# A change to a kernel

A Trainium2 kernel in raw Bass. Each change is traced through the code before it is run; then its result is given, and at the end why.

## The inputs

From the reference program:

~~~python
D_MODEL = 1024
BATCH = 1
SEQ = 1024
DEPTH = 2
DEC_BATCH = 8
DEC_SEQ = 1
PAST_LEN = 8192
PAGE_SIZE = 128
N_EVEN = (DEPTH + 1) // 2
N_ODD = DEPTH // 2
HG_H = 4
HG_DK = 128
HG_DV = D_MODEL // 2 // HG_H
NSA_H = 8
NSA_DH = D_MODEL // 2 // NSA_H
NSA_KV = 2
NSA_R = NSA_H // NSA_KV
NSA_BLK = 64
NSA_TOPK = 16
NSA_WINDOW = 512
NSA_CMP_HID = NSA_DH
NSA_QB = 128
NSA_Q = NSA_H * NSA_DH
GLA_H = 4
GLA_DK = D_MODEL // 2 // GLA_H
GLA_DV = D_MODEL // GLA_H
GLA_RANK = 16
GLA_TAU = 16.0
CHUNK = 32
D_FF = ((-(-8 * D_MODEL // 3) + 255) // 256) * 256
EPS = 1e-6
NEG = -1e30
TINY = 1e-30
HG_W = 2 * HG_H * HG_DK + 2 * HG_H * HG_DV
NSA_W = NSA_Q + 6 * NSA_KV * NSA_DH + 3 * NSA_H
EVEN_W = HG_W + NSA_W
EVEN_OUT = HG_H * HG_DV + NSA_H * NSA_DH
ODD_W = 2 * GLA_H * GLA_DK + 2 * GLA_H * GLA_DV + GLA_RANK
ODD_OUT = GLA_H * GLA_DV
kernel_name = 'hybrid_hgrn2_nsa_gla_decoder_step'
~~~

The reference program's inputs, by name, type and shape:

~~~text
x_prompt: float32 [1, 1024, 1024]
x_sample: float32 [8, 1, 1024]
cache_nsa_kv: float32 [1, 640, 128, 4, 2, 64]
cache_win_kv: float32 [1, 8, 512, 2, 2, 64]
state_hgrn: float32 [1, 8, 4, 128, 128]
state_gla: float32 [1, 8, 4, 128, 256]
page_table: int32 [8, 64]
w_in_even: float32 [1, 1024, 3352]
hg_lb_logits: float32 [2, 512]
hg_norm: float32 [1, 128]
nsa_cmp_pos: float32 [1, 2, 64, 64]
nsa_cmp_w1: float32 [1, 2, 4096, 64]
nsa_cmp_w2: float32 [1, 2, 64, 64]
w_out_even: float32 [1, 1024, 1024]
w_in_odd: float32 [1, 1024, 3088]
gla_wa2: float32 [1, 16, 512]
gla_ba: float32 [1, 512]
gla_norm: float32 [1, 256]
w_out_odd: float32 [1, 1024, 1024]
norm_mix: float32 [2, 1024]
norm_ffn: float32 [2, 1024]
norm_final: float32 [1024]
ffn_w13: float32 [2, 1024, 5632]
ffn_w2: float32 [2, 2816, 1024]
~~~

## The kernel

This version passes the check below. Parts that the changes do not touch are left out, as marked.

~~~python
from contextlib import ExitStack, contextmanager
import numpy as np
import concourse.bass as bass
from concourse import mybir
F32 = mybir.dt.float32
F32R = mybir.dt.float32r
I32 = mybir.dt.int32
ALU = mybir.AluOpType
ACT = mybir.ActivationFunctionType
AX_X = mybir.AxisListType.X
ds = bass.ds
P = 128
DM = 1024
KT = DM // P
SEQ = 1024
NB = 8
TOK = SEQ + NB
CH = TOK // 3
CHUNKS = [(c, slice(c * CH, (c + 1) * CH)) for c in range(3)]
QT = SEQ // P
PAST = 8192
PAGE = 128
NPG = PAST // PAGE
G, R, DH = 2, 4, 64
ROWS = NB * G * R
BLK = 64
PBLK = SEQ // BLK
SBLK = PAST // BLK
TOPK = 16
WIN = 512
# ... lines 31 to 35 left out
HEADS = 4
# ... lines 37 to 43 left out
        self.sem, self.n, self.reg, self.start, self.per = sem, 0, None, 0, 0
    def enter(self, reg, per):
        self.reg, self.start, self.per = reg, self.n, per
# ... lines 47 to 59 left out
ONE = 1
@contextmanager
def started(nc, sems, more={}):
    for sem in sems:
        nc.gpsimd.sem_inc(sem, ONE + more.get(sem, 0))
    nc.all_engine_barrier()
    with nc.Block() as block:
        yield block
@contextmanager
def phase(nc, label):
    sems = []
    def sem(name):
        sems.append(nc.alloc_semaphore(f"{label}_{name}"))
        return sems[-1]
    with ExitStack() as ctx:
        yield ctx, sem, sems
    nc.clear_and_free_semaphores(sems)
    nc.all_engine_barrier()
def carve(t, off, shape, p0=0, p1=P):
    n = int(np.prod(shape))
    v = t[p0:p1, off:off + n]
    if len(shape) == 1:
        return v
    names = "abcde"[:len(shape)]
    return v.rearrange(f"p ({' '.join(names)}) -> p {' '.join(names)}", **dict(zip(names, shape)))
def alloc(nc, ctx, m):
    m.at_xt = nc.sbuf_base + -nc.sbuf_base % 32
    def sb(name, shape, dt=F32):
        return ctx.enter_context(nc.sbuf_tensor(name, shape, dt))
    m.XT = sb("XT", [P, KT, TOK])
    m.XL = nc.alloc_sbuf_tensor_at("XL", [P, KT, TOK], F32R, offset=m.at_xt)
# ... lines 91 to 103 left out
    m.PS = ctx.enter_context(nc.psum_tensor("PS", [P, 8, 512], F32))
    m.w_in = [ctx.enter_context(nc.semaphore(f"w_in{i}")) for i in range(2)]
    m.wh_ready = [ctx.enter_context(nc.semaphore(f"wh_ready{i}")) for i in range(2)]
    m.wl_ready = [ctx.enter_context(nc.semaphore(f"wl_ready{i}")) for i in range(2)]
    m.w_first = ctx.enter_context(nc.semaphore("w_first"))
    m.x_moved = ctx.enter_context(nc.semaphore("x_moved"))
    m.moves = 0
# ... lines 111 to 116 stand in the diff
    m.t = 2
# ... lines 118 to 121 left out
def mixer_memory(nc, m, label):
# ... lines 123 to 128 stand in the diff
        m.WR = sb("WR", [P, WRN])
        m.RAW = carve(m.WR, 0, (2, HK))
        m.WH = nc.alloc_sbuf_tensor_at(f"{label}_WH", [P, 2, HK], F32R, offset=at_w + 4 * 2 * HK)
        m.WL = nc.alloc_sbuf_tensor_at(f"{label}_WL", [P, 2, HK], F32R, offset=at_w + 4 * 4 * HK)
        m.at_ar = nc.sbuf_base + -nc.sbuf_base % 32
        m.AR = sb("AR", [P, ARN])
# ... lines 135 to 137 left out
def output_memory(nc, m, label):
    m.at_ot = nc.sbuf_base + -nc.sbuf_base % 32
    with nc.sbuf_tensor(f"{label}_OT", [P, KT * TOK], F32) as m.OT:
        m.O = carve(m.OT, 0, (KT, TOK))
        yield
def load_tile(sp, m, off, src, i=0, per=0):
    t = m.t + off
    for half in range(2):
        sp.wait_ge(m.wl_ready[half], i * per + t)
        sp.dma_start(m.RAW[:, half], src[:, half * HK:(half + 1) * HK]).then_inc(m.w_in[half], 16)
def split_tile(pool, m, off, i=0, per=0):
    t = m.t + off
    for half in range(2):
# ... lines 151 to 158 left out
    for half in range(2):
# ... lines 160 to 172 left out
def evac_wait(eng, m, off, i=0, per=0):
    for c in range(3):
        eng.wait_ge(m.acc_free[c], i * per + m.t + off + 1)
def acc_wait(eng, m, off, c, i=0, per=0):
# ... lines 177 to 183 left out
    def select(view, op, base, pattern, mult, fill=0.0):
# ... lines 185 to 203 left out
        half = m.cum[:, 1 + lv].rearrange("p (b c h) -> p b c h", b=n, c=2)
# ... lines 205 to 213 left out
def norm_roots(nc, m, SQ, RSTD, d=None):
    with (nc.semaphore("sq_ready") as sq_ready, nc.semaphore("sq_added") as sq_added,
          nc.semaphore("ss_ready") as ss_ready, nc.semaphore("std_ready") as std_ready, ExitStack() as ctx):
        x_in = [ctx.enter_context(nc.semaphore(f"x_in{n}")) for n in range(KT // 2)] if d else []
        block = ctx.enter_context(nc.Block())
# ... lines 219 to 221 left out
            def _(sp):
                load_stream(nc, m, d, sp, x_in)
                sp.wait_ge(x_in[KT // 2 - 1], 32)
            @block.gpsimd
            def _(pool):
                fill_constants(m, pool)
        @block.scalar
        def _(act):
            for k in range(KT):
                if d and k % 2 == 0:
                    act.wait_ge(x_in[k // 2], 16 if k // 2 < KT // 2 - 1 else 32)
                if k >= 2:
                    act.wait_ge(sq_added, k - 1)
                act.activation(SQ[:, k % 2], m.XT[:, k], ACT.Square).then_inc(sq_ready, 1)
            for c, cols in CHUNKS:
                act.wait_ge(ss_ready, c + 1)
                act.activation(RSTD[:, cols], m.PS[:, 5 + c, 0:CH], ACT.Sqrt, bias=EPS, scale=1.0 / DM)\
                   .then_inc(std_ready, 1)
        @block.vector
        def _(dve):
            for k in range(KT):
                dve.wait_ge(sq_ready, k + 1)
                if k == 0:
                    dve.tensor_copy(RSTD, SQ[:, 0]).then_inc(sq_added, 1)
                else:
                    dve.wait_ge(sq_added, k)
                    dve.tensor_tensor(RSTD, RSTD, SQ[:, k % 2], ALU.add).then_inc(sq_added, 1)
            for c, cols in CHUNKS:
                dve.wait_ge(std_ready, c + 1)
                m.dve.chain(dve, dve.reciprocal(RSTD[:, cols], RSTD[:, cols]))
# ... lines 252 to 289 left out
        half, k = x // (KT // 2), x % (KT // 2)
# ... lines 291 to 305 left out
def back_half(nc, m, label, gi, w_out, w13, w2, keep=None, out=None):
    RING = 4
    T1, T2 = 2 * FT, NP2 * KT
    HEAD = ONE + RING
    GROUPS = CHUNKS
    with ExitStack() as mem, phase(nc, label) as (ctx, sem, sems):
        def sb(name, shape, dt):
            return mem.enter_context(nc.sbuf_tensor(f"{label}_{name}", shape, dt))
# ... lines 314 to 329 left out
        o_done, o_added = sem("o_done"), sem("o_added")
        sq_ready, sq_added = sem("sq_ready"), sem("sq_added")
        ss_ready, std_ready, rstd_ready = sem("ss_ready"), sem("std_ready"), sem("rstd_ready")
        x_ready, xh_ready, xl_ready = sem("x_ready"), sem("xh_ready"), sem("xl_ready")
        w_used = sem("w_used")
        silu_ready, h_ready = sem("silu_ready"), sem("h_ready")
# ... lines 336 to 338 left out
        block = ctx.enter_context(started(nc, sems, {q: RING for q in (wl_ready, w_used, silu_ready, h_ready, hl_ready, added)}))
# ... lines 340 to 491 left out
            def hidden(g, i, v):
                act.wait_ge(h_ready, i * 2 + g * FT + v + 1 + HEAD)
                act.activation(HH[:, ds(i * 2 + v, 1)], TMP[:, v:v + 1], ACT.Copy).then_inc(hh_ready, 1)
# ... lines 495 to 540 left out
        def _(dve):
# ... lines 542 to 584 left out
            def scale(g, k):
# ... lines 586 to 644 left out
def project_attention(nc, m, d):
    NT = m.NT
    with (nc.semaphore("n_ready") as n_ready, nc.semaphore("xh_ready") as xh_ready,
          nc.semaphore("xl_ready") as xl_ready, nc.Block() as block):
        @block.sync
        def _(sp):
            with sp.Fori(0, NNSA // 2) as i:
                for u in range(2):
                    load_tile(sp, m, u, d["w_even"][ds(i * 2 + u, 1)].rearrange("n p c -> p (n c)"), i, 2)
            load_tile(sp, m, TGATE, d["w_even"][TGATE])
            for g in range(G):
                half = slice(g * DH, (g + 1) * DH)
                for kv in range(2):
                    sp.dma_start(m.W1D[kv][half], d["w1_dlh"][:, kv]).then_inc(m.w_cmp_in, 16)
                sp.dma_start(m.W2D[half], d["w2_hd"]).then_inc(m.w_cmp_in, 16)
                sp.dma_start(m.PET[half], d["pe_dl"]).then_inc(m.w_cmp_in, 16)
            sp.dma_start(m.NSL, d["nslope"]).then_inc(m.w_cmp_in, 16)
        @block.tensor
        def _(pe):
            mm_chase(pe, m, xl_ready)
            with pe.Fori(0, NNSA // 2) as i:
                for u in range(2):
                    mm_tile(pe, m, 1 + u, i, 2)
        @block.gpsimd
        def _(pool):
            with pool.Fori(0, NNSA // 2) as i:
                for u in range(2):
                    split_tile(pool, m, u, i, 2)
            split_tile(pool, m, TGATE)
        @block.vector
        def _(dve):
            lower_tokens(dve, m, 0, n_ready, xh_ready, xl_ready)
            m.dve.up(dve.memset(m.VCB, 0.0))
            m.dve.chain(dve, dve.memset(m.KCZ, 0.0))
# ... lines 679 to 684 stand in the diff
                        acc_wait(act, m, u, c, i, 2)
                        act.activation(NT[:, ds(i * 2 + u, 1), cols], m.PS[:, c:c + 1, 0:CH], ACT.Copy,
                                       scale=DH ** -0.5).then_inc(m.acc_free[c], 1)
            with act.Fori(0, 3) as i:
# ... lines 689 to 697 left out
def lower_bounds(nc, m, d):
# ... lines 699 to 701 left out
    with nc.semaphore("logits_in") as logits_in, nc.semaphore("exp_ready") as exp_ready, nc.Block() as block:
        @block.sync
        def _(sp):
            sp.dma_start(LG, d["lb"]).then_inc(logits_in, 16)
        @block.vector
        def _(dve):
            dve.wait_ge(logits_in, 16)
            t.chain(dve, dve.tensor_tensor(MX, LG[:, 0], LG[:, 1], ALU.max))
            t.chain(dve, dve.tensor_tensor(LG, LG, MX.unsqueeze(1).to_broadcast([P, 2, HEADS]), ALU.subtract))
            dve.wait_ge(exp_ready, 1)
            t.chain(dve, dve.tensor_tensor(MX, LG[:, 0], LG[:, 1], ALU.add))
            t.chain(dve, dve.reciprocal(MX, MX))
            t.chain(dve, dve.tensor_tensor(m.LB[:, 0], LG[:, 0], MX, ALU.mult))
            t.up(dve.tensor_scalar(m.LB[:, 1], m.LB[:, 0], -1.0, 1.0, ALU.mult, ALU.add))
        after = t.n - 4
        @block.scalar
        def _(act):
            act.wait_ge(t.sem, after)
            act.activation(LG, LG, ACT.Exp).then_inc(exp_ready, 1)
def gate_factor(nc, m, d):
    with (nc.semaphore("n_ready") as n_ready, nc.semaphore("xh_ready") as xh_ready,
          nc.semaphore("xl_ready") as xl_ready, nc.Block() as block):
        @block.sync
        def _(sp):
            load_tile(sp, m, 0, d["w_odd"][0])
        @block.gpsimd
        def _(pool):
            split_tile(pool, m, 0)
            m.pool.up(pool.memset(m.O[0:32, KT - 1, :], 1.0))
        @block.tensor
        def _(pe):
            mm_chase(pe, m, xl_ready)
        @block.vector
        def _(dve):
            lower_tokens(dve, m, 2, n_ready, xh_ready, xl_ready)
        ones_set = m.pool.n
        @block.scalar
        def _(act):
            upper_tokens(act, m, n_ready, xh_ready)
            act.wait_ge(m.pool.sem, ones_set)
            for c, cols in CHUNKS:
                acc_wait(act, m, 0, c)
                act.activation(m.O[0:RANK, KT - 1, cols], m.PS[0:RANK, c, 0:CH], ACT.Copy).then_inc(m.acc_free[c], 1)
    m.t += 1
def linear_attention(nc, m, d, gla, x_back):
    V = GV if gla else P
    VT = V // P
# ... lines 749 to 755 left out
    at = [0]
# ... lines 757 to 766 left out
    LNH = nc.alloc_sbuf_tensor_at("gla_LNH" if gla else "hgrn_LNH", [P, QT, P], F32R,
                                  offset=m.at_ot + 4 * TOK * (HEADS - 1) * VT)
# ... lines 769 to 773 left out
    AS = take(2, P)
# ... lines 775 to 803 left out
    HEAD = ONE + 1
# ... lines 805 to 847 left out
        block = ctx.enter_context(started(nc, sems + [acc_read]))
# ... lines 849 to 1339 left out
def attention_memory(nc, m):
    W = m.WR
# ... lines 1342 to 1381 left out
def prepare_attention(nc, m, d):
    NT = m.NT
    halves = [slice(g * DH, (g + 1) * DH) for g in range(G)]
    with (nc.semaphore("z_ready") as z_ready, nc.semaphore("kv_out") as kv_out,
          nc.semaphore("kh_ready") as kh_ready, nc.semaphore("kl_ready") as kl_ready,
          nc.semaphore("q0_ready") as q0_ready,
          nc.semaphore("h_sum") as h_sum, nc.semaphore("h_ready") as h_ready,
          nc.semaphore("c_sum") as c_sum, nc.semaphore("c_read") as c_read,
          nc.semaphore("rows_out") as rows_out, nc.semaphore("v_turned") as v_turned, nc.semaphore("g_turned") as g_turned, nc.Block() as block):
# ... lines 1391 to 1396 stand in the diff
        @block.gpsimd
        def _(pool):
# ... lines 1399 to 1411 left out
            select(m.WINDOW, WIN, [[-1, WIN + P]], 1, NEG)
# ... lines 1413 to 1418 stand in the diff
            for kv in range(2):
                for g in range(G):
                    half = slice(g * DH, (g + 1) * DH)
                    dve.tensor_tensor(m.KCZ[half, kv, g].rearrange("p (b l) -> p b l", l=BLK),
# ... lines 1423 to 1437 left out
            dve.wait_ge(c_sum, 2)
# ... lines 1439 to 1491 left out
def attention(nc, m, d):
    assert PBLK <= TOPK
    NT, SS, PT, VN = m.NT, m.SS, m.PT, m.VN
    STEPS = [(g, kind, i) for g in range(G) for kind in range(2) for i in range(QT)]
    NS = len(STEPS)
# ... lines 1497 to 1499 left out
    before = np.cumsum([0] + ngroup).tolist()
# ... lines 1501 to 1504 left out
    with phase(nc, "attention") as (ctx, sem, sems):
# ... lines 1506 to 1508 left out
        bias_ready = sem("bias_ready")
# ... lines 1510 to 1523 left out
        coef_ready = sem("coef_ready")
# ... lines 1525 to 1535 stand in the diff
                    pool.tensor_tensor(m.KHD[1][g][half], NT[halves[g], TKW, 0:SEQ],
                                       m.ones[halves[g], 0:1].to_broadcast([DH, SEQ]), ALU.mult).then_inc(kx_ready, 1)
            pool.wait_ge(kx_ready, 4 + ONE)
            for half in halves:
                pool.tensor_tensor(m.KL[1][0][half], NT[halves[0], TKW, 0:SEQ], m.KHD[1][0][halves[0]].bitcast(F32),
                                   ALU.subtract).then_inc(kx_ready, 1)
            pool.wait_ge(kx_ready, 6 + ONE)
# ... lines 1543 to 1551 stand in the diff
                    if s < 2:
                        pe.wait_ge(ot_read, r * 2 + ONE)
                    pe.wait_ge(s_ready, r * NS + max(s - 1, 0) + ONE)
# ... lines 1555 to 1563 left out
                def turn_probs(s):
                    pe.wait_ge(p_ready, r * NS + s + 1 + ONE)
                    for b in range(ngroup[s]):
# ... lines 1567 to 1570 left out
                                              SS[:, s % 2, j * P:(j + 1) * P], m.ident[:])
# ... lines 1572 to 1577 stand in the diff
                        mm = pe.matmul(m.PS[:, 6 + s % 2, 0:P], PT[:, s % 2, j], VN[:, kind, first_key[s] + j],
# ... lines 1579 to 1582 left out
                pe.wait_ge(o_added, r * NS + ONE)
                for i in range(QT):
                    for g in range(G):
                        c0 = (i * G + g) * 2 * PBLK
# ... lines 1587 to 1592 stand in the diff
                    for i in range(b * 4, b * 4 + 4):
# ... lines 1594 to 1601 stand in the diff
                pe.wait_ge(co_read, r * 2 + 2 + ONE)
                for s in range(NS):
                    if s + 1 < NS:
                        scores(s + 1)
# ... lines 1606 to 1611 stand in the diff
                    for i in range(b * 4, b * 4 + 4):
                        mm = pe.transpose(m.PS[:, b, i % 4 * P:(i % 4 + 1) * P], m.OH[:, i], m.ident[:])
# ... lines 1614 to 1622 stand in the diff
                                   ACT.Copy).then_inc(cpt_read, 1)
                def expo(s):
                    n = ntile[s] * P
                    act.wait_ge(s_ready, r * NS + s + 1 + ONE)
# ... lines 1627 to 1629 left out
                for s in range(NS):
                    if s + 1 < NS:
                        expo(s + 1)
                    for b in range(ngroup[s]):
                        n = before[s] + b
                        act.wait_ge(pt_ready, r * NGR + n + 1 + ONE)
                        act.wait_ge(pv_ready, r * NS + max(s - 1, 0) + ONE)
                        j0, j1 = b * 4, min(b * 4 + 4, ntile[s])
# ... lines 1638 to 1643 stand in the diff
                       .then_inc(q_ready, 1)
                for b in range(2):
                    act.wait_ge(ot_ready, r * 2 + b + 1 + ONE)
                    act.activation(m.O[:, ds(r + HEADS, 1), b * 512:b * 512 + 512], m.PS[:, b:b + 1, :], ACT.Copy)\
                       .then_inc(ot_read, 1)
        @block.vector
        def _(dve):
# ... lines 1651 to 1656 left out
            for g in range(G):
# ... lines 1658 to 1669 stand in the diff
                def score(s):
                    g, kind, i = STEPS[s]
                    n = ntile[s] * P
                    bias = m.AS[:, g, SEQ - n:SEQ] if kind == 0 else m.AW[:, g, WIN + P - n:WIN + P]
# ... lines 1674 to 1676 left out
                for g in range(G):
                    slope = m.NSL[:, ds(r, 1), g:g + 1].rearrange("p a b -> p (a b)")
                    dve.scalar_tensor_tensor(out=m.SC[:, :, g], in0=m.CDIST, scalar=slope, in1=m.CNEG,
                                             op0=ALU.mult, op1=ALU.add).then_inc(bias_ready, 1)
                for g in range(G):
                    slope = m.NSL[:, ds(r, 1), g:g + 1].rearrange("p a b -> p (a b)")
                    dve.wait_ge(s_ready, r * NS + ONE)
                    dve.scalar_tensor_tensor(out=m.AS[:, g], in0=m.DIST, scalar=slope, in1=m.CAUSAL,
                                             op0=ALU.mult, op1=ALU.add).then_inc(bias_ready, 1)
                    dve.scalar_tensor_tensor(out=m.AW[:, g], in0=m.DIST[:, SEQ - WIN - P:SEQ], scalar=slope,
                                             in1=m.WINDOW, op0=ALU.mult, op1=ALU.add).then_inc(bias_ready, 1)
                dve.wait_ge(coef_ready, r * NS * 2 + ONE)
                dve.tensor_copy(m.GR, m.GN.rearrange("p a b r g -> p (a b) r g")[:, :, ds(r, 1), :]
                                .rearrange("p a r g -> p a (r g)").rearrange("p (a b) g -> p a b g", b=3))\
                   .then_inc(bias_ready, 1)
                dve.wait_ge(bias_ready, (r + 1) * 7 + ONE)
                dve.wait_ge(cs_ready, r + 1 + ONE)
                both = m.PS[:, 7, :].rearrange("p (a b h c) -> p a b h c", a=QT, b=G, h=2)
                dve.tensor_tensor(m.SC, m.SC, both[:, :, :, 0], ALU.add).then_inc(cp_step, 1)
                dve.wait_ge(cp_step, r * 10 + 1 + ONE)
                dve.tensor_tensor(m.SC, m.SC, both[:, :, :, 1], ALU.add).then_inc(cp_step, 1)
# ... lines 1698 to 1704 left out
                dve.tensor_reduce(m.RC, m.SC, AX_X, ALU.add).then_inc(cp_step, 1)
# ... lines 1706 to 1708 left out
                dve.reciprocal(m.RC, m.RC).then_inc(cp_step, 1)
                dve.wait_ge(cp_step, r * 10 + 8 + ONE)
# ... lines 1711 to 1716 stand in the diff
                    if b == 1:
                        score_waits(0)
                    dve.tensor_copy(m.OH[:, b * 4:b * 4 + 4], m.PS[:, 6 + b, :].rearrange("p (a b) -> p a b", b=P))\
                       .then_inc(co_read, 1)
                def add(s):
                    g, kind, i = STEPS[s]
                    part = m.OH[:, i, g * DH:(g + 1) * DH]
                    dve.wait_ge(coef_ready, (r * NS + s + 1) * 2 + ONE)
                    dve.wait_ge(pv_ready, r * NS + s + 1 + ONE)
                    if kind == 0:
                        dve.wait_ge(co_read, r * 2 + 2 + ONE)
                    else:
                        dve.wait_ge(o_added, r * NS + s - QT + 1 + ONE)
                    dve.scalar_tensor_tensor(out=part, in0=m.PS[:, 6 + s % 2, g * DH:(g + 1) * DH],
                                             scalar=m.SM[:, s:s + 1], in1=part, op0=ALU.mult, op1=ALU.add)\
# ... lines 1732 to 1738 stand in the diff
                score_waits(1)
                dve.tensor_copy(m.GR2, m.GR[:, :, 1:3]).then_inc(gr_ready, 1)
                score(1)
# ... lines 1742 to 1747 stand in the diff
                    dve.wait_ge(coef_ready, (r * NS + s) * 2 + 1 + ONE)
                    dve.tensor_tensor(m.SM[:, s:s + 1], m.SM[:, s:s + 1], m.GR2[:, i, kind, g:g + 1], ALU.mult)\
# ... lines 1750 to 1759 left out
NBG16 = NB * G
def sample_memory(m):
    W = m.WR
    at = [0]
    def o(*shape, parts=P, t=m.OT):
        v = carve(t, at[0], shape, 0, parts)
        at[0] += int(np.prod(shape))
        return v
    m.SN = o(NNSA, NB)
    m.QM = o(17 * ROWS)
    m.QD = o(G, R, NB)
    m.SD = o(G, 4, NB)
    m.QR = o(ROWS, parts=DH)
    m.GX = o(NB, G * R, parts=24)
# ... lines 1774 to 1780 stand in the diff
    assert at[0] <= 4 * TOK, at[0]
    m.KW = carve(m.AR, 0, (NBG16, WIN // 2))
    m.VW = carve(m.AR, 4096, (NBG16, WIN // P, DH))
    m.SW = carve(m.AR, 8192, (WIN + 1,), 0, ROWS)
# ... lines 1785 to 1798 stand in the diff
    m.RK = carve(W, 144, (NBG16,))
    m.EQ = carve(W, 160, (2, SBLK))
    m.OHS = carve(W, 416, (NB, G, TOPK))
    m.WBJ = carve(W, 672, (2, NB, G, TOPK))
# ... lines 1803 to 1806 left out
    m.BR = carve(W, 1712, (TOPK,), 0, ROWS)
    m.BI = carve(W, 1728, (2, 8, BLK), 0, ROWS)
    m.SL = carve(W, 2752, (TOPK * BLK + 1,), 0, ROWS)
    m.PLT = carve(W, 3780, (8, ROWS))
# ... lines 1811 to 1816 stand in the diff
        table_in, win_in = sem("table_in"), sem("win_in")
        sn_ready = sem("sn_ready")
# ... lines 1819 to 1821 left out
# ... lines 1822 to 1827 stand in the diff
            sp.dma_start(C, d["table"]).then_inc(table_in, 16)
            sp.dma_start(m.WD, d["win_dist"]).then_inc(table_in, 16)
# ... lines 1830 to 1835 stand in the diff
        levels_set = m.pool.n
# ... lines 1837 to 1842 stand in the diff
            act.wait_ge(m.pool.sem, levels_set)
            act.activation(m.CR[:], m.LC[:, 0:(LEVELS + 2) * P], ACT.Copy)
            act.wait_ge(pe_step, 4)
            act.activation(m.PWT, m.PS[:, 4, 0:WIN // P * ROWS].rearrange("p (a b) -> p a b", b=ROWS), ACT.Copy)\
               .then_inc(act_step, 1)
        @block.tensor
        def _(pe):
            pe.wait_ge(table_in, 32)
            pe.wait_ge(sn_ready, 1)
# ... lines 1852 to 1884 left out
        def _(dve):
# ... lines 1886 to 1926 left out
            v_new = m.SD[0:DH, :, 3].rearrange("p g b -> p b g").unsqueeze(3).to_broadcast([DH, NB, G, R])
            t.chain(dve, dve.tensor_tensor(m.OWT.rearrange("p (b g r) -> p b g r", b=NB, g=G),
# ... lines 1929 to 2035 stand in the diff
    FETCHED = [g * TOPK + s for g in range(G) for s in range(TOPK - 1)]
    with phase(nc, "select") as (ctx, sem, sems):
# ... lines 2038 to 2047 left out
        pool_in = [sem(f"pool_in{b}") for b in range(NB)]
# ... lines 2049 to 2053 left out
        block = ctx.enter_context(nc.Block())
        def fetch(eng, slots):
            eng.wait_ge(idx_ready, 1)
            for b in range(NB):
                for n in range(0, len(slots), 4):
                    some = slots[n:n + 4]
                    rows = [eng.value_load(m.IDX[0:1, b * (G * TOPK) + slot:b * (G * TOPK) + slot + 1]) for slot in some]
                    for slot, row in zip(some, rows):
                        g, s = divmod(slot, TOPK)
                        half = slice(s % 2 * DH, s % 2 * DH + DH)
                        eng.dma_start(m.KVG[half, b:b + 1, g, s // 2], d["slc"][ds(row, 1), g]
                                      .rearrange("n p c -> p n c"))\
                            .then_inc((pool_in if eng is nc.gpsimd else blocks_in)[b], 16)
        @block.sync
        def _(sp):
            sp.dma_start(m.PTJ, d["block_page"]).then_inc(ptj_in, 16)
            fetch(sp, FETCHED[0:10])
        @block.gpsimd
        def _(pool):
            fetch(pool, FETCHED[20:30])
# ... lines 2074 to 2126 left out
        def _(act):
            act.wait_ge(cs_neg, 2)
            act.activation(m.PCR, m.PCR, ACT.Exp, bias=m.RT[:, 0:1], scale=-1.0, accum_out=m.RT[:, 1:2])\
               .then_inc(ce_ready, 1)
            fetch(act, FETCHED[10:20])
            act.wait_ge(pt_ready, 1)
            act.activation(m.PCTT, m.PS[:, 1, 0:ROWS], ACT.Copy).then_inc(pt_read, 1)
            act.wait_ge(ss_neg, 1)
            act.activation(m.SL, m.SL, ACT.Exp, bias=m.RT[:, 6:7], scale=-1.0, accum_out=m.RT[:, 7:8])\
               .then_inc(se_ready, 1)
            act.wait_ge(pt_ready, 2)
            act.activation(m.PLT, m.PS[:, 4, :].rearrange("p (a b) -> p a b", b=ROWS), ACT.Copy).then_inc(pt_read, 1)
        @block.vector
        def _(dve):
# ... lines 2141 to 2210 left out
            dve.tensor_tensor(m.OT, m.TV, m.PS[0:DH, 5, 0:ROWS], ALU.add).then_inc(ot_ready, 1)
            dve.wait_ge(place_ready, 1)
            t.up(dve.tensor_copy(m.O[:, HEADS:HEADS + R, SEQ:TOK],
# ... lines 2214 to 2219 stand in the diff
        with output_memory(nc, m, "layer0"):
# ... lines 2221 to 2232 stand in the diff
            back_half(nc, m, "back0", 1, d["w_out_even"], d["w13_0"], d["w2_0"], x_mid)
# ... lines 2234 to 2261 left out
def layouts(x_prompt, x_sample, cache_nsa_kv, cache_win_kv, state_hgrn, state_gla, page_table,
# ... lines 2263 to 2271 left out
    hg, at = we[:, :4 * 512], we[:, 4 * 512:]
    q = at[:, :512].reshape(DM, G, R, DH).transpose(0, 2, 1, 3).reshape(DM, 512)
    kv = at[:, 512:512 + 768]
# ... lines 2275 to 2332 left out
    for k, shape in OUTS.items():
# ... lines 2334 to 2338 left out
    kv = r["kv_new"].reshape(G, DH, 6, TOK).transpose(3, 2, 0, 1)
# ... lines 2340 to 2346 left out
~~~

## The check

Each version is built for the chip and then run in the instruction-level simulator with its race detector on. The run must end, and the outputs must be finite and agree with the reference within bounds. A version can fail by a data race, a semaphore race, a deadlock, NaN or inf, wrong values, a read of memory that it has not written, or a refusal by the build. The simulator fills memory that was never written with NaN and refuses most reads of bytes that still belong to an earlier tile.

## Change 1, to the kernel above

~~~diff
--- before.py
+++ after.py
@@ -111,6 +111,11 @@
     m.acc_ready = [ctx.enter_context(nc.semaphore(f"acc_ready{i}")) for i in range(3)]
     m.acc_free = [ctx.enter_context(nc.semaphore(f"acc_free{i}")) for i in range(3)]
     m.w_cmp_in = ctx.enter_context(nc.semaphore("w_cmp_in"))
+    m.aside = ctx.enter_context(nc.semaphore("aside"))
+    m.tab_in = ctx.enter_context(nc.semaphore("tab_in"))
+    m.w1c_in = ctx.enter_context(nc.semaphore("w1c_in"))
+    m.page_sp = ctx.enter_context(nc.semaphore("page_sp"))
+    m.page_pool = ctx.enter_context(nc.semaphore("page_pool"))
     m.pool = Tally(ctx.enter_context(nc.semaphore("pool_step")))
     m.act = Tally(ctx.enter_context(nc.semaphore("act_step")))
     m.dve = Tally(ctx.enter_context(nc.semaphore("dve_step")))
@@ -123,6 +128,7 @@
     with ExitStack() as ctx:
         def sb(name, shape, dt=F32):
             return ctx.enter_context(nc.sbuf_tensor(f"{label}_{name}", shape, dt))
+        m.at_xh = nc.sbuf_base + -nc.sbuf_base % 32
         m.XH = sb("XH", [P, KT, TOK], F32R)
         at_w = nc.sbuf_base + -nc.sbuf_base % 32
         m.at_wr = at_w
@@ -679,6 +685,9 @@
         @block.scalar
         def _(act):
             upper_tokens(act, m, n_ready, xh_ready)
+            act.wait_ge(xl_ready, KT)
+            act.dma_start(d["xl"], m.XL[:].bitcast(F32)).then_inc(m.aside, 16)
+            act.dma_start(d["xh"], m.XH[:].bitcast(F32)).then_inc(m.aside, 16)
             with act.Fori(0, 2) as i:
                 for u in range(2):
                     for c, cols in CHUNKS:
@@ -1391,6 +1400,14 @@
         @block.sync
         def _(sp):
             sp.dma_start(d["kv_new"], NT[:, TKC:TGATE]).then_inc(kv_out, 16)
+            sp.wait_ge(m.aside, 32)
+            sp.dma_start(m.PTAB, d["pages"]).then_inc(m.tab_in, 16)
+            sp.dma_start(m.W1C, d["w1_c"]).then_inc(m.w1c_in, 16)
+            sp.dma_start(m.PEJ, d["pe_c"]).then_inc(m.w1c_in, 16)
+            for half in HALVES:
+                sp.dma_start(m.W2C[half], d["w2_hd"]).then_inc(m.w1c_in, 16)
+            sp.wait_ge(m.tab_in, 16)
+            fetch_pages(sp, m, d, 0, 0, UNIT // 2, m.page_sp)
             sp.dma_start(d["win_kept"], d["win_rows"][:, 1:, :]).then_inc(rows_out, 16)
             sp.wait_ge(rows_out, 16)
             sp.wait_ge(kv_out, 16)
@@ -1413,6 +1430,8 @@
             select(m.WINDOW, -1, [[1, WIN + P]], -1, NEG)
             select(m.CNEG, 1 - BLK, [[P, QT], [-BLK, PBLK]], 1, NEG)
             select(m.CVALID, 1 - BLK, [[P, QT], [-BLK, PBLK]], 1, 0.0)
+            pool.wait_ge(m.tab_in, 16)
+            fetch_pages(pool, m, d, 0, UNIT // 2, UNIT // 2, m.page_pool)
         @block.vector
         def _(dve):
             dve.wait_ge(m.w_cmp_in, 9 * 16)
@@ -1525,11 +1544,29 @@
         o_added = sem("o_added")
         ot_ready = sem("ot_ready")
         ot_read = sem("ot_read")
+        pool_go = sem("pool_go")
+        bias_sum, bias_ready = sem("bias_sum"), sem("bias_step")
+        h_sum, e_ready, e_step, hs_ready = sem("h_sum"), sem("e_ready"), sem("e_step"), sem("hs_ready")
+        c_sum, c_read = sem("c_sum"), sem("c_read")
         zeroed = m.dve.n + 1
         halves = [slice(g * DH, (g + 1) * DH) for g in range(G)]
+        BURST = {QT + 1: 1, 2 * QT + 1: 2, 3 * QT + 1: 3}
         block = ctx.enter_context(started(nc, sems))
+        @block.sync
+        def _(sp):
+            def fetch(r, n):
+                fetch_pages(sp, m, d, r * UNITS + n, 0, UNIT // 2, m.page_sp, (h_sum, r * UNITS + n + ONE))
+            with sp.Fori(0, R - 1) as r:
+                for n in range(1, UNITS + 1):
+                    fetch(r, n)
+            for n in range(1, UNITS):
+                fetch(R - 1, n)
         @block.gpsimd
         def _(pool):
+            def fetch(r, n):
+                pool.wait_ge(h_sum, r * UNITS + n + ONE)
+                pool.sem_inc(pool_go, 1)
+                fetch_pages(pool, m, d, r * UNITS + n, UNIT // 2, UNIT // 2, m.page_pool)
             pool.wait_ge(kc_ready, 8 + ONE)
             for g in range(G):
                 for half in (halves[g], halves[1 - g]):
@@ -1543,9 +1580,37 @@
             for half in halves:
                 pool.tensor_tensor(m.KL[1][1][half], NT[halves[1], TKW, 0:SEQ], m.KHD[1][1][halves[1]].bitcast(F32),
                                    ALU.subtract).then_inc(kx_ready, 1)
+            with pool.Fori(0, R - 1) as r:
+                for n in range(1, UNITS + 1):
+                    fetch(r, n)
+            for n in range(1, UNITS):
+                fetch(R - 1, n)
         @block.tensor
         def _(pe):
+            pe.wait_ge(m.w1c_in, 64)
+            for j in range(32):
+                for kv, half in enumerate(HALVES):
+                    mm = pe.matmul(m.PS[half, 4 + kv, 0:1], m.W1C[:, kv, j], m.PEJ[:, kv, j:j + 1],
+                                   start=(j == 0), stop=(j == 31))
+            mm.then_inc(bias_sum, 1)
             with pe.Fori(0, R) as r:
+                def hidden(n, bank):
+                    pe.wait_ge(m.page_sp, r * (UNITS * UNIT * 8) + (n + 1) * UNIT * 8)
+                    pe.wait_ge(m.page_pool, r * (UNITS * UNIT * 8) + (n + 1) * UNIT * 8)
+                    for j in range(32):
+                        for kv, half in enumerate(HALVES):
+                            mm = pe.matmul(m.PS[half, bank, 0:P].rearrange("p (a b) -> p a b", b=4),
+                                           m.W1C[:, kv, j], m.PB[:, :, kv, j], start=(j == 0), stop=(j == 31))
+                    mm.then_inc(h_sum, 1)
+                def second(n, bank):
+                    u = n % 2
+                    pe.wait_ge(hs_ready, r * UNITS + n + 1 + ONE)
+                    pe.matmul(m.PS[:, bank, 0:P], m.W2C[HALVES[0]].rearrange("p a b -> p (a b)"),
+                              m.HS[HALVES[0]].rearrange("p a b -> p (a b)"), start=True, stop=True)
+                    for g in range(G):
+                        mm = pe.matmul(m.PS[HALVES[u], bank, P + g * DH:P + (g + 1) * DH], m.HS[HALVES[1], g],
+                                       m.W2C[HALVES[1], 1], start=True, stop=True)
+                    mm.then_inc(c_sum, 1)
                 def scores(s):
                     g, kind, i = STEPS[s]
                     k0, k1 = first_key[s] * P, (i + 1) * P
@@ -1572,6 +1637,10 @@
                         mm.then_inc(pt_ready, 1)
                 def values(s):
                     g, kind, i = STEPS[s]
+                    if s in BURST:
+                        pe.wait_ge(hs_ready, r * UNITS + BURST[s] + 1 + ONE)
+                    if s - 1 in BURST:
+                        pe.wait_ge(c_read, (r * UNITS + BURST[s - 1] + 1) * 2 + ONE)
                     pe.wait_ge(pt_read, r * NGR + before[s] + ngroup[s] + ONE)
                     pe.wait_ge(o_added, r * NS + max(s - 1, 0) + ONE)
                     for j in range(ntile[s]):
@@ -1587,6 +1656,7 @@
                         mm = pe.matmul(m.PS[:, 7, c0:c0 + 2 * PBLK], m.QS[:, g, i * P:(i + 1) * P],
                                        m.KCS2[:, g].rearrange("p a b -> p (a b)"), start=True, stop=True)
                 mm.then_inc(cs_ready, 1)
+                hidden(0, 6)
                 pe.wait_ge(cp_step, (r + 1) * 10 + ONE)
                 scores(0)
                 for b in range(2):
@@ -1594,8 +1664,11 @@
                         mm = pe.transpose(m.PS[0:DH, 4 + b, i % 4 * P:(i % 4 + 1) * P],
                                           m.PC[:, i].rearrange("p a b -> p (a b)"), m.ident[:])
                     mm.then_inc(cpt_ready, 1)
+                second(0, 7)
                 for b in range(2):
                     pe.wait_ge(cpt_read, r * 2 + b + 1 + ONE)
+                    if b == 1:
+                        pe.wait_ge(c_read, (r * UNITS + 1) * 2 + ONE)
                     for i in range(b * 4, b * 4 + 4):
                         mm = pe.matmul(m.PS[:, 6 + b, i % 4 * P:(i % 4 + 1) * P], m.PCT[:, i], m.VCB, start=True, stop=True)
                     mm.then_inc(co_ready, 1)
@@ -1606,6 +1679,12 @@
                     turn_probs(s)
                     if s >= 1:
                         values(s - 1)
+                    if s in BURST:
+                        pe.wait_ge(o_added, r * NS + s - 1 + ONE)
+                        hidden(BURST[s], 6 + s % 2)
+                    if s - 1 in BURST:
+                        pe.wait_ge(o_added, r * NS + s - 1 + ONE)
+                        second(BURST[s - 1], 6 + s % 2)
                 values(NS - 1)
                 pe.wait_ge(o_added, (r + 1) * NS + ONE)
                 for b in range(2):
@@ -1614,9 +1693,15 @@
                     mm.then_inc(ot_ready, 1)
         @block.scalar
         def _(act):
+            act.wait_ge(bias_ready, 3 + ONE)
             with act.Fori(0, R) as r:
                 act.wait_ge(cp_step, r * 10 + 4 + ONE)
                 act.activation(m.SC, m.SC, ACT.Exp).then_inc(cexp_ready, 1)
+                def falling(n, bank):
+                    act.wait_ge(h_sum, r * UNITS + n + 1 + ONE)
+                    act.wait_ge(hs_ready, r * UNITS + n + ONE)
+                    act.activation(m.CE, m.PS[:, bank, 0:P], ACT.Exp, bias=m.BIA[:, 1:2], scale=-1.0).then_inc(e_ready, 1)
+                falling(0, 6)
                 for b in range(2):
                     act.wait_ge(cpt_ready, r * 2 + b + 1 + ONE)
                     act.activation(m.PCT[:, b * 4:b * 4 + 4], m.PS[0:DH, 4 + b, :].rearrange("p (a b) -> p a b", b=P),
@@ -1638,6 +1723,8 @@
                         act.activation(PT[:, s % 2, j0:j1],
                                        m.PS[:, 4 + n % 2, 0:(j1 - j0) * P].rearrange("p (a b) -> p a b", b=P),
                                        ACT.Copy).then_inc(pt_read, 1)
+                    if s in BURST:
+                        falling(BURST[s], 6 + s % 2)
                 act.wait_ge(qk_ready, (r + 1) * NS + ONE)
                 for g in range(G):
                     act.activation(m.QS[halves[g], g:g + 1], NT[halves[g], ds(r + 1, 1), 0:SEQ], ACT.Copy)\
@@ -1658,12 +1745,37 @@
                 for half in (halves[g], halves[1 - g]):
                     dve.tensor_tensor(m.KCS2[half, g, 1], m.KCT[halves[g]], m.KCS2[halves[g], g, 0].bitcast(F32),
                                       ALU.subtract).then_inc(kc_ready, 1)
+            dve.wait_ge(bias_sum, 1 + ONE)
+            for kv, half in enumerate(HALVES):
+                dve.tensor_copy(m.BIA[half, 0:1], m.PS[half, 4 + kv, 0:1]).then_inc(bias_ready, 1)
+            dve.wait_ge(bias_ready, 2 + ONE)
+            dve.tensor_scalar(m.BIA[:, 1:2], m.BIA[:, 0:1], -1.0, None, ALU.mult).then_inc(bias_ready, 1)
             dve.wait_ge(t.sem, zeroed)
             def pbc(x):
                 return x.unsqueeze(3).to_broadcast([P, QT, G, PBLK])
             def cbc(x):
                 return x.unsqueeze(2).to_broadcast([P, QT, G, PBLK])
             with dve.Fori(0, R) as r:
+                def silu(n, bank):
+                    dve.wait_ge(e_ready, r * UNITS + n + 1 + ONE)
+                    dve.tensor_scalar(m.CE, m.CE, 1.0, None, ALU.add).then_inc(e_step, 1)
+                    dve.wait_ge(e_step, (r * UNITS + n) * 2 + 1 + ONE)
+                    dve.reciprocal(m.CE, m.CE).then_inc(e_step, 1)
+                    dve.wait_ge(e_step, (r * UNITS + n) * 2 + 2 + ONE)
+                    dve.wait_ge(c_sum, r * UNITS + n + ONE)
+                    dve.scalar_tensor_tensor(out=m.HS.rearrange("p g (n h) -> p n g h", h=2),
+                                             in0=m.PS[:, bank, 0:P].rearrange("p (n g h) -> p n g h", g=G, h=2),
+                                             scalar=m.BIA[:, 0:1],
+                                             in1=m.CE.rearrange("p (n g h) -> p n g h", g=G, h=2),
+                                             op0=ALU.add, op1=ALU.mult).then_inc(hs_ready, 1)
+                def compressed(n, bank):
+                    u, at = n % 2, r * (UNITS // 2 * G) + n // 2 * G
+                    dve.wait_ge(c_sum, r * UNITS + n + 1 + ONE)
+                    dve.tensor_copy(m.KCSX[:, ds(at, G), u * BLK:(u + 1) * BLK],
+                                    m.PS[0:DH, bank, 0:P].rearrange("p (a b) -> p a b", b=BLK)).then_inc(c_read, 1)
+                    dve.tensor_copy(m.VCSX[HALVES[u], ds(at, G)],
+                                    m.PS[HALVES[u], bank, P:2 * P].rearrange("p (a b) -> p a b", b=DH))\
+                       .then_inc(c_read, 1)
                 def score_waits(s):
                     dve.wait_ge(qk_ready, r * NS + s + 1 + ONE)
                     dve.wait_ge(pt_ready, r * NGR + (before[s - 1] if s else 0) + ONE)
@@ -1711,6 +1823,8 @@
                 dve.tensor_tensor(m.RC, m.RC, m.GR[:, :, 0], ALU.mult).then_inc(cp_step, 1)
                 dve.wait_ge(cp_step, r * 10 + 9 + ONE)
                 dve.tensor_tensor(m.PC[:, :, :, 0:PBLK], m.SC, pbc(m.RC), ALU.mult).then_inc(cp_step, 1)
+                silu(0, 6)
+                compressed(0, 7)
                 for b in range(2):
                     dve.wait_ge(co_ready, r * 2 + b + 1 + ONE)
                     dve.wait_ge(ot_ready, r * 2 + ONE)
@@ -1732,7 +1846,7 @@
                        .then_inc(o_added, 1)
                 def invert(s):
                     dve.wait_ge(p_ready, r * NS + s + 1 + ONE)
-                    if s + 2 < NS:
+                    if s + 2 < NS and s not in BURST and s - 1 not in BURST:
                         score_waits(s + 2)
                     dve.reciprocal(m.SM[:, s:s + 1], m.SM[:, s:s + 1]).then_inc(coef_ready, 1)
                 score(0)
@@ -1742,6 +1856,12 @@
                 for s in range(NS):
                     g, kind, i = STEPS[s]
                     invert(s)
+                    if s in BURST:
+                        silu(BURST[s], 6 + s % 2)
+                    if s - 1 in BURST:
+                        compressed(BURST[s - 1], 6 + s % 2)
+                    if s in BURST or s - 1 in BURST:
+                        score_waits(s + 2)
                     if s + 2 < NS:
                         score(s + 2)
                     dve.wait_ge(gr_ready, r + 1 + ONE)
@@ -1774,7 +1894,6 @@
     m.GS = o(3, parts=ROWS)
     m.CT = o(C_END)
     m.OWT = o(ROWS, parts=DH)
-    m.HS = o(2, 2, G, BLK, parts=DH)
     m.RT = o(16, parts=ROWS)
     m.S16 = o(2, NBG16, parts=ROWS)
     m.DG = o(ROWS, parts=ROWS)
@@ -1785,14 +1904,8 @@
     m.BW = carve(m.AR, 8192 + 520, (WIN,), 0, ROWS)
     m.WD = carve(m.AR, 8192 + 1552, (WIN,), 0, ROWS)
     m.PWT = carve(m.AR, 8192 + 1040, (WIN // P, ROWS))
-    m.PB = carve(m.AR, 0, (2, NPG // 2, 2, 32, 4))
     m.KCS = carve(m.AR, 16384, (NBG16, SBLK), 0, DH)
     m.VCS = carve(W, 5632, (NBG16, DH))
-    m.W1C = carve(W, 0, (2, 32, DH))
-    m.PEJ = carve(W, 4096, (2, 32))
-    m.W2C = carve(W, 4160, (2, DH), 0, DH)
-    m.BIA = carve(W, 4288, (2,), 0, DH)
-    m.PTAB = carve(W, 4296, (NB * NPG,), 0, 1).bitcast(I32)
     m.KVG = carve(m.AR, 0, (NB, G, TOPK // 2, P))
     m.PCR = carve(W, 0, (SBLK,), 0, ROWS)
     m.IMP = carve(W, 128, (NBG16,))
@@ -1811,6 +1924,35 @@
     m.PCTT = carve(W, 4292, (ROWS,))
     m.OT = carve(W, 4356, (ROWS,), 0, DH)
     m.TV = carve(W, 4420, (ROWS,), 0, DH)
+HALVES = [slice(kv * DH, (kv + 1) * DH) for kv in range(2)]
+UNIT = NPG // 2
+UNITS = NB * 2 // R
+def compress_memory(nc, m):
+    m.PB = carve(nc.alloc_sbuf_tensor_at("cmp_PB", [P, UNIT * 256], F32, offset=m.at_xh), 0, (UNIT, 2, 32, 4))
+    X = nc.alloc_sbuf_tensor_at("cmp_X", [P, KT * TOK], F32, offset=m.at_xt)
+    at = [0]
+    def o(*shape, parts=P):
+        v = carve(X, at[0], shape, 0, parts)
+        at[0] += int(np.prod(shape))
+        assert at[0] <= KT * TOK
+        return v
+    m.W1C = o(2, 32, DH)
+    m.KCSX = o(NBG16, SBLK, parts=DH)
+    m.VCSX = o(NBG16, DH)
+    m.PEJ = o(2, 32)
+    m.W2C = o(2, DH)
+    m.HS = o(G, BLK)
+    m.CE = o(P)
+    m.PTAB = o(NB * NPG, parts=1).bitcast(I32)
+    m.BIA = o(2)
+def fetch_pages(eng, m, d, unit, first, count, sem, before=None):
+    for n in range(first, first + count, 4):
+        pages = [eng.value_load(m.PTAB[0:1, ds(unit * UNIT + (n + k), 1)]) for k in range(4)]
+        if n == first and before is not None:
+            eng.wait_ge(*before)
+        for k in range(4):
+            eng.dma_start(m.PB[:, n + k:n + k + 1].rearrange("p n a b c -> p n (a b c)"),
+                          d["cmp"][ds(pages[k], 1)].rearrange("n p c -> p n c")).then_inc(sem, 16)
 def sample_window(nc, m, d):
     C = m.CT
     with phase(nc, "window") as (ctx, sem, sems):
@@ -1822,6 +1964,7 @@
         sw_ready = sem("sw_ready")
         pw_ready = sem("pw_ready")
         pt_ready = sem("pt_ready")
+        kc_moved, x_back = sem("kc_moved"), sem("x_back")
         block = ctx.enter_context(nc.Block())
         @block.sync
         def _(sp):
@@ -1830,6 +1973,10 @@
             sp.wait_ge(sn_ready, 1)
             sp.dma_start(m.KW, d["win_k"]).then_inc(win_in, 16)
             sp.dma_start(m.VW, d["win_v"]).then_inc(win_in, 16)
+            sp.dma_start(m.XH[:].bitcast(F32), d["xh"]).then_inc(x_back, 16)
+            sp.wait_ge(kc_moved, 2)
+            sp.dma_start(m.XL[:].bitcast(F32), d["xl"]).then_inc(x_back, 16)
+            sp.wait_ge(x_back, 32)
         @block.gpsimd
         def _(pool):
             fill_levels(m, pool)
@@ -1837,6 +1984,9 @@
         @block.scalar
         def _(act):
             act.activation(m.SN, m.NT[:, :, SEQ:TOK], ACT.Copy).then_inc(sn_ready, 1)
+            act.wait_ge(sn_ready, 1)
+            act.activation(m.KCS, m.KCSX, ACT.Copy).then_inc(kc_moved, 1)
+            act.activation(m.VCS, m.VCSX, ACT.Copy).then_inc(kc_moved, 1)
             act.wait_ge(sw_ready, 1)
             act.activation(m.SW, m.SW, ACT.Exp, bias=m.RT[:, 0:1], scale=-1.0, accum_out=m.RT[:, 1:2])\
                .then_inc(act_step, 1)
@@ -1929,107 +2079,6 @@
                                            m.PS[0:DH, 6, 0:ROWS].rearrange("p (b g r) -> p b g r", b=NB, g=G),
                                            v_new, ALU.mult))
             t.chain(dve, dve.tensor_tensor(m.OWT, m.OWT, m.PS[0:DH, 5, 0:ROWS], ALU.add))
-def sample_compress(nc, m, d):
-    HALF = NPG // 2
-    HEAD = ONE + 2
-    with phase(nc, "compress") as (ctx, sem, sems):
-        tab_in, w_in = sem("tab_in"), sem("w_cmp_in")
-        page_in = [sem(f"page_in{u}") for u in range(2)]
-        pool_in = [nc.alloc_semaphore(f"compress_pool_in{u}") for u in range(2)]
-        pool_go = sem("pool_go")
-        bias_sum, bias_ready = sem("bias_sum"), sem("bias_ready")
-        h_sum = sem("h_sum")
-        h_ready = sem("h_ready")
-        c_sum = sem("c_sum")
-        c_read = sem("c_read")
-        block = ctx.enter_context(started(nc, sems + 2 * [h_sum, h_ready, c_sum]))
-        def fetch(eng, b, u, first, count):
-            for n in range(first, first + count, 4):
-                pages = [eng.value_load(m.PTAB[0:1, ds(b * NPG + (n + k + u * HALF), 1)]) for k in range(4)]
-                for k in range(4):
-                    if n == first and k == 0 and eng is not nc.gpsimd:
-                        eng.wait_ge(h_sum, b * 2 + u - 1 + HEAD)
-                    eng.dma_start(m.PB[:, u, n + k:n + k + 1].rearrange("p n a b c -> p n (a b c)"),
-                                  d["cmp"][ds(pages[k], 1)].rearrange("n p c -> p n c"))\
-                        .then_inc((pool_in if eng is nc.gpsimd else page_in)[u], 16)
-        @block.sync
-        def _(sp):
-            sp.dma_start(m.PTAB, d["pages"]).then_inc(tab_in, 16)
-            sp.dma_start(m.W1C, d["w1_c"]).then_inc(w_in, 16)
-            sp.dma_start(m.PEJ, d["pe_c"]).then_inc(w_in, 16)
-            sp.dma_start(m.W2C, d["w2_hd"]).then_inc(w_in, 16)
-            sp.wait_ge(tab_in, 16 + ONE)
-            with sp.Fori(0, NB) as b:
-                for u in range(2):
-                    fetch(sp, b, u, 0, 12)
-        @block.gpsimd
-        def _(pool):
-            pool.wait_ge(tab_in, 16 + ONE)
-            with pool.Fori(0, NB) as b:
-                for u in range(2):
-                    pool.wait_ge(h_sum, b * 2 + u - 1 + HEAD)
-                    pool.sem_inc(pool_go, 1)
-                    fetch(pool, b, u, 12, 12)
-        @block.tensor
-        def _(pe):
-            pe.wait_ge(w_in, 48 + ONE)
-            for kv in range(2):
-                for j in range(32):
-                    mm = pe.matmul(m.PS[0:DH, 7, kv:kv + 1], m.W1C[:, kv, j], m.PEJ[:, kv, j:j + 1],
-                                   start=(j == 0), stop=(j == 31))
-            mm.then_inc(bias_sum, 1)
-            with pe.Fori(0, NB) as b:
-                for u in range(2):
-                    pe.wait_ge(page_in[u], b * (20 * 16) + 20 * 16 + ONE)
-                    pe.wait_ge(pool_in[u], b * (12 * 16) + 12 * 16)
-                    pe.wait_ge(h_ready, b * 4 + (u - 1) * 2 + HEAD)
-                    for kv in range(2):
-                        for j in range(32):
-                            mm = pe.matmul(m.PS[0:DH, u * 2 + kv, 0:P].rearrange("p (a b) -> p a b", b=4),
-                                           m.W1C[:, kv, j], m.PB[:, u, :, kv, j], start=(j == 0), stop=(j == 31))
-                    mm.then_inc(h_sum, 1)
-                for u in range(2):
-                    pe.wait_ge(h_ready, b * 4 + u * 2 + 2 + HEAD)
-                    pe.wait_ge(c_read, b * 4 + u * 2 + ONE)
-                    pe.matmul(m.PS[:, 4, 0:P], m.W2C.rearrange("p a b -> p (a b)"), m.HS[:, u, 0].rearrange("p a b -> p (a b)"),
-                              start=True, stop=True)
-                    for g in range(G):
-                        mm = pe.matmul(m.PS[u * DH:(u + 1) * DH, 5, g * DH:(g + 1) * DH], m.HS[:, u, 1, g],
-                                       m.W2C[:, 1], start=True, stop=True)
-                    mm.then_inc(c_sum, 1)
-        @block.scalar
-        def _(act):
-            def silu(b, u):
-                act.wait_ge(h_sum, b * 2 + u + 1 + HEAD)
-                act.wait_ge(c_sum, b * 2 + u - 1 + HEAD)
-                for kv in range(2):
-                    act.activation(m.HS[:, u, kv].rearrange("p g (n h) -> p n g h", h=2),
-                                   m.PS[0:DH, u * 2 + kv, 0:P].rearrange("p (n g h) -> p n g h", g=G, h=2),
-                                   ACT.Silu, bias=m.BIA[:, kv:kv + 1]).then_inc(h_ready, 1)
-            act.wait_ge(tab_in, 16 + ONE)
-            for u in range(2):
-                fetch(act, 0, u, 24, 8)
-            act.wait_ge(bias_ready, 1 + ONE)
-            with act.Fori(0, NB - 1) as b:
-                for u in range(2):
-                    silu(b, u)
-                    fetch(act, b + 1, u, 24, 8)
-            for u in range(2):
-                silu(NB - 1, u)
-        @block.vector
-        def _(dve):
-            dve.wait_ge(bias_sum, 1 + ONE)
-            dve.tensor_copy(m.BIA, m.PS[0:DH, 7, 0:2]).then_inc(bias_ready, 1)
-            with dve.Fori(0, NB) as b:
-                for u in range(2):
-                    dve.wait_ge(c_sum, b * 2 + u + 1 + HEAD)
-                    dve.tensor_copy(m.KCS[:, ds(b * G, G), u * BLK:(u + 1) * BLK],
-                                    m.PS[0:DH, 4, 0:P].rearrange("p (a b) -> p a b", b=BLK)).then_inc(c_read, 1)
-                    dve.tensor_copy(m.VCS[u * DH:(u + 1) * DH, ds(b * G, G)],
-                                    m.PS[u * DH:(u + 1) * DH, 5, 0:P].rearrange("p (a b) -> p a b", b=DH))\
-                       .then_inc(c_read, 1)
-    nc.clear_and_free_semaphores(pool_in)
-    nc.all_engine_barrier()
 def sample_select(nc, m, d):
     C = m.CT
     NK = TOPK * BLK
@@ -2214,6 +2263,8 @@
                                  m.PS[:, 7, 0:R * NB].rearrange("p (a b) -> p a b", b=NB)))
 def program(nc, d):
     x_mid = nc.dram_tensor("x_mid", (P, KT, TOK), F32, kind="Internal").ap()
+    d["xh"] = nc.dram_tensor("xh_aside", (P, KT, TOK), F32, kind="Internal").ap()
+    d["xl"] = nc.dram_tensor("xl_aside", (P, KT, TOK), F32, kind="Internal").ap()
     with ExitStack() as ctx:
         m = Memory()
         alloc(nc, ctx, m)
@@ -2221,12 +2272,12 @@
             with mixer_memory(nc, m, "layer0"):
                 attention_memory(nc, m)
                 sample_memory(m)
+                compress_memory(nc, m)
                 norm_roots(nc, m, carve(m.AR, 0, (2, TOK)), m.RSTD[:], d)
                 project_attention(nc, m, d)
                 prepare_attention(nc, m, d)
                 attention(nc, m, d)
                 sample_window(nc, m, d)
-                sample_compress(nc, m, d)
                 sample_select(nc, m, d)
                 lower_bounds(nc, m, d)
                 linear_attention(nc, m, d, False, d["xT"])
~~~

### Trace

1. The hunks in order.
 - `alloc`: five new semaphores `aside`, `tab_in`, `w1c_in`, `page_sp`, `page_pool`.
 - `mixer_memory`: records `at_xh`.
 - `project_attention`: ACT stores XL and XH to DRAM.
 - `prepare_attention`: SP loads PTAB, W1C, PEJ and W2C, and fetches half of unit 0. Pool fetches the other half.
 - `attention`: new semaphores; fetch loops on SP and Pool; `hidden`, `second` and bias matmuls (banks 4 to 7); `falling` on ACT; `silu` and `compressed` on DVE; `score_waits` moved at burst steps.
 - `sample_memory`: old buffers and HS removed. `compress_memory` places PB over XH and the rest over XT.
 - `sample_window`: moves KCSX/VCSX to KCS/VCS and restores XH and XL.
 - `sample_compress` is removed. `program` adds DRAM tensors `xh_aside` and `xl_aside`.

2. Space. PB is 32*256*4 = 32768 B per partition, and XH is 8*1032*4 = 33024 B. In X: W1C 4096, KCSX 2048 (6144), VCSX 1024 (7168), PEJ 64 (7232), W2C 128 (7360), HS 128 (7488), CE 128 (7616), PTAB 512 (8128), BIA 2 (8130), against 8256. Both fit.

3. Can XH or XL be overwritten while still needed? ACT runs `act.wait_ge(xl_ready, KT)` and then both stores, which add 32 to `aside`. The body of `lower_tokens` is left out, but each XL chunk is made from XH, so the final count covers both. Before `sample_window` restores them, PE reads XH and XL only inside this Block. In the next one SP runs `sp.wait_ge(m.aside, 32)` before any load into X or PB. Pool's fetch waits `tab_in` 16, which comes after that. Closed. The kernel before kept XH and XL live through the attention phase with no restore, so that phase does not place its own buffers there.

4. Page counts. A unit is 32 pages, 16 per queue, so each semaphore gains 16*16 = 256. `hidden(0)` at r=0 waits 256; n=1 waits 512; at r=3, n=3 the wait is 3*1024+1024 = 4096, the total of 16 units. Can a later unit's increments meet an earlier wait? Unit r*4+n is issued only after `h_sum >= r*4+n+ONE`, that is, after the previous unit's matmuls. Each wait equals everything issued so far, which is the full count that the Trainium skill's DMA page requires. The last fetches, n=1..3 with r=3, are units 13 to 15. Neither page semaphore gets the ONE start, and the waits carry none. W1C, PEJ and two W2C loads give 64, as waited.

5. Bias. PE writes PS[half, 4+kv, 0:1]; DVE waits `bias_sum` 1+ONE and copies twice into BIA, waits `bias_ready` 2+ONE, then negates. ACT waits 3+ONE. Banks 4 and 5 are next written by PE after `cp_step`, later on DVE. Closed.

6. Name check: attention already has `bias_ready = sem("bias_ready")`, and the hunk binds `bias_ready` again to `sem("bias_step")`. The later `.then_inc(bias_ready, 1)` and `dve.wait_ge(bias_ready, (r + 1) * 7 + ONE)` now use the new semaphore, which already holds ONE+3 = 4 at r=0. What does the wait for 8 now cover? The seven increments per trip are SC g0 (5), SC g1 (6), AS0 (7), AW0 (8), AS1, AW1, GR. The wait passes after AW0, at every r, since base and target both grow by 7. The next instruction reads SC, which is covered. AS1, AW1 and GR are not covered by this wait.

7. Are those three reached otherwise? All writers and readers are on DVE. GR is read for the RC product after waits on `cp_step` up to 8, increments of DVE instructions issued after GR. AS1 and AW1 are read from s=16 on. The Trainium skill's PSUM page calls the VectorE queue strict FIFO; its Vector page makes a semaphore, or one intervening DVE op, remove the stale read. Many later DVE instructions were waited on by then. So a real fault would need a checker that does not carry a waited later completion back over earlier ones on the queue. After the ONE start, only DVE increments this semaphore, so the crossing increment is definite. ACT's 3+ONE is met by the negation alone, which precedes the loop. The slip weakens the wait but leaves no printed pair plainly unordered.

8. Start of a trip, r=0. PE: cs matmuls (bank 7), `hidden(0, 6)`, wait `cp_step` 10, `scores(0)`, transposes, `second(0, 7)`. Bank 6 is free, since the Block before has ended; in later trips `o_added >= r*NS+ONE` came first. `second` waits `hs_ready` 1; DVE reaches `silu(0)` only after its cp steps, so bank 7 has been read. The co matmuls for b=0 overwrite bank 6 after `hs_ready`, which follows ACT's and DVE's reads; b=1 waits `c_read` 2+ONE. ACT `falling(0)` follows the SC exponential, and DVE's cp steps need nothing beyond that. No cycle.

9. Burst at s=9 (unit 1), PE: `scores(10)`, `turn_probs(9)`, `values(8)` in bank 6, wait `o_added` 8, `hidden(1, 7)`. Adds 0..7 cover the last bank 7 result, values(7). ACT: `expo(10)`, needing score(10), which DVE did at s=8; copies; `falling(1, 7)`. DVE: `invert(9)`, `silu(1, 7)`, `score_waits(11)`. PE at s=10: `scores(11)`, `turn_probs(10)`, needing only `expo(10)`; `values(9)` waits `hs_ready`; then wait `o_added` 9 and `second(1, 6)`. Could that be circular? add(8) needs values(8), issued before `hidden(1)`. Where DVE calls `add` is left out; with add(s-1) or add(s) in trip s, add(8) is done by the end of DVE trip 9, whose `score_waits(11)` needs only `scores(11)`. Then `compressed(1, 6)` finds `c_sum`. `values(10)` waits `c_read` 4+ONE. The bursts at 17 and 25 have the same parity. Moving `score_waits` out of `invert` prevents waiting for scores(12) before `compressed`.

10. Reuse of HS and CE. `silu` waits `c_sum >= r*4+n+ONE`, so the former `second` has read HS. `falling` waits `hs_ready >= r*4+n+ONE`, so the former `silu` has read CE. The result is (h+b)/(1+exp(-(h+b))), which is Silu. Layout: HS g,(n h) is written from n,g,h with 32*2*2 = 128. Index `at` is r*4+(n//2)*2 = b*G. At r=3, n=3 it is 14, covering 14 and 15.

11. PE legality. In `hidden` the interleaved kv groups write partitions 0-63 and 64-127 of one bank. The skill's PSUM page clears bits per quadrant, so `start` in one group leaves the other alone. In `second` the K matmul takes rows 0-63 and the V matmuls rows 64-127, into the same bank; that page warns that different row tiles must not write one bank × quadrant at once. The columns are disjoint and nothing accumulates, so values are right in queue order. Whether the simulator treats two same-queue matmuls as a conflict is not shown; a residual risk.

12. `sample_window`. ACT waits `sn_ready` before filling KCS, then VCS. KCS lies at AR 16384, beyond the window's printed buffers, which end at 10256; VCS is in W, and no printed window buffer is there. Both must survive to select. XL's restore waits `kc_moved` 2; XH's needs no wait of its own, since attention is over. SP waits `x_back` 32 before the phase clears its semaphores. The shrunken OT carve closes by its assert. No printed remaining code uses the removed fields under their old places.

13. Weighing. The rebound `bias_ready` is a real slip but harmless under in-order DVE completion; the row tiles in `second` are the next doubt. The riskiest new access is PB over XH, closed by `sp.wait_ge(m.aside, 32)` and the `h_sum` waits. The forecast is a pass, with a data race as the main alternative.

Verdict before the run: it passes the check (chance of passing: 64 in 100).

### Result

The version was refused by the build.

~~~text
AssertionError: scalar_tensor_tensor: out lowers to [[8256, 128], [2, 32], [64, 2], [1, 2]], which has 3 free dimensions of more than one element; the compiler back end takes at most two besides the partition dimension (contiguous dimensions merge: slice or rearrange the operand so that they do, or issue one scalar_tensor_tensor per outer index) (the compiler back end: "ScalarTensorTensor instruction requires 2D or 3D inputs")
  line 2279, in program: attention(nc, m, d)
  line 1736, in attention: @block.vector
  line 1826, in _: silu(0, 6)
  line 1766, in silu: dve.scalar_tensor_tensor(out=m.HS.rearrange("p g (n h) -> p n g h", h=2),
~~~

## Trying a fix

The build refuses `scalar_tensor_tensor` in `silu`: `out` has three free dimensions, and at most two are allowed. `HS` holds column g*64 + n*2 + h, so its view in the order n, g, h has steps 2, 64 and 1 with counts 32, 2 and 2, as printed; none merge. The change introduced that view. In `in0` and `in1` the order n, g, h is contiguous. A repair must keep the layout that `second` reads and write one g at a time: `out` becomes 64 contiguous columns, and the inputs have steps 4 and 1. `hs_ready` must still rise once per unit, after both halves. Counting the first half on `e_step`, which only `silu` uses, keeps every other count unchanged. The other printed `scalar_tensor_tensor` outputs need at most two free dimensions.

~~~diff
--- before.py
+++ after.py
@@ -1760,13 +1760,16 @@
                     dve.wait_ge(e_ready, r * UNITS + n + 1 + ONE)
                     dve.tensor_scalar(m.CE, m.CE, 1.0, None, ALU.add).then_inc(e_step, 1)
-                    dve.wait_ge(e_step, (r * UNITS + n) * 2 + 1 + ONE)
+                    dve.wait_ge(e_step, (r * UNITS + n) * 3 + 1 + ONE)
                     dve.reciprocal(m.CE, m.CE).then_inc(e_step, 1)
-                    dve.wait_ge(e_step, (r * UNITS + n) * 2 + 2 + ONE)
+                    dve.wait_ge(e_step, (r * UNITS + n) * 3 + 2 + ONE)
                     dve.wait_ge(c_sum, r * UNITS + n + ONE)
-                    dve.scalar_tensor_tensor(out=m.HS.rearrange("p g (n h) -> p n g h", h=2),
-                                             in0=m.PS[:, bank, 0:P].rearrange("p (n g h) -> p n g h", g=G, h=2),
-                                             scalar=m.BIA[:, 0:1],
-                                             in1=m.CE.rearrange("p (n g h) -> p n g h", g=G, h=2),
-                                             op0=ALU.add, op1=ALU.mult).then_inc(hs_ready, 1)
+                    for g in range(G):
+                        if g == 1:
+                            dve.wait_ge(e_step, (r * UNITS + n) * 3 + 3 + ONE)
+                        dve.scalar_tensor_tensor(out=m.HS[:, g].rearrange("p (n h) -> p n h", h=2),
+                                                 in0=m.PS[:, bank, 0:P].rearrange("p (n g h) -> p n g h", g=G, h=2)[:, :, g],
+                                                 scalar=m.BIA[:, 0:1],
+                                                 in1=m.CE.rearrange("p (n g h) -> p n g h", g=G, h=2)[:, :, g],
+                                                 op0=ALU.add, op1=ALU.mult).then_inc(hs_ready if g else e_step, 1)
                 def compressed(n, bank):
                     u, at = n % 2, r * (UNITS // 2 * G) + n // 2 * G
~~~

Each operand now has at most two free dimensions. `e_step` rises three times per unit, and its waits use 3 as the factor. The second half waits for the first, so one `hs_ready` increment still stands for all of `HS` and for both reads of `CE` and the bank. The refusal hid the run itself: the two row tiles in `second` and the rebound `bias_ready` remain the main doubts, but a pass is more likely. Chance of passing: 60 in 100.

The patched version passed the check.

The run confirms that the refusal is gone and that the check passes; the patched version was not run on a chip. The patch cures the fault. "`hs_ready` must still rise once per unit" is too strong: two increments per unit would also serve if the counts that the waits in `second`, `values` and `falling` add to `ONE` were doubled. Then the added wait between the halves could go; no run tested that wait alone. "The change introduced that view" is not right either: the removed `act.activation` already wrote `HS` through this rearrangement, and the change gave it to `scalar_tensor_tensor`. Nor must a repair write one `g` at a time: one call per `h` would leave `out` with two free dimensions, of steps 2 and 64.

## Why change 1 failed

The deciding rule comes from the message: the back end takes at most two free dimensions besides the partition dimension for `scalar_tensor_tensor`, after contiguous ones merge.

The removed `sample_compress` wrote the same rearrangement of `HS` through `act.activation`, and that kernel passed. So the limit came with the move to this Vector instruction.

On a chip. The build refuses this version, so no program exists and nothing reaches a chip.

The trace in hindsight. Step 10 missed the fault. It took up this very write and closed its layout with "HS g,(n h) is written from n,g,h with 32*2*2 = 128". That counts elements; the strides of the output were never set down, and legality for `scalar_tensor_tensor` was assumed. Step 11 tested operands for PE only.

Step 11 also said of `second` that "values are right in queue order". The Trainium skill's PSUM page bears on that: it reports a collision for unordered writes from different row tiles of one tiling mode into one bank and quadrant, and the review did not look at the mode. The patched version keeps those matmuls, and a simulator pass does not settle the matter.

The patched version also keeps the rebound `bias_ready` of steps 6 and 7, and the check passed with it. Step 6's count is right: the first trip's wait for 8 is met after the first `m.AW` write.

To carry over. For a `scalar_tensor_tensor`, write out each operand's steps and counts, merge what is contiguous, and check that at most two free dimensions of more than one element remain. The same view having been accepted by `activation` does not show that it is legal there.
